# Modulated transformer stack with latent attention, RWKV recurrence and feed-forward blocks

A Trainium2 kernel in Tile, and a series of changes to it. Each change is traced through the code, then its result is given.

The activations lie feature-major as eight [128, 512] tiles, and weights stream through three `wraw` slots into high and low parts for three-term products. The `rwkv` part first builds the mixes and projections, then runs rounds in which letters of `ORDER1` resume generators: `keys`, `feat`, `gram` and `values` per head pair, with `solve` inverting blocks as filler work. Results go through DRAM tiles such as `kd`, `ard`, `bakd`, `vtd` and `dt` into `load`, `load_rest` and `load_inverse`, after which `pre` and `chain` run the recurrence. SBUF and PSUM tiles share slots by tag, for example 22 of `t` and 18 of `s`. The scheduler derives waits from tile accesses, and `tail_in_order` sets `self.nc = _InOrder(self.tc, self.fill)`, so the compute instructions that `rwkv` issues through it go to each engine in written order until `free` replaces it.

## The inputs

The reference program's inputs, by name, type and shape:

~~~text
x: float32 [1, 512, 1024]
c: float32 [1, 1024]
ada_w: float32 [2, 1024, 9216]
ada_b: float32 [2, 9216]
norm_g: float32 [2, 3, 1024]
ffn_w_in: float32 [2, 2, 1024, 5632]
ffn_w_out: float32 [2, 2, 2816, 1024]
final_g: float32 [1024]
rel_table: float32 [32, 16]
mla_w_in: float32 [1, 1024, 672]
mla_q_norm: float32 [1, 384]
mla_w_uq: float32 [1, 384, 1536]
mla_kv_norm: float32 [1, 256]
mla_w_ukv: float32 [1, 256, 2048]
mla_w_out: float32 [1, 1024, 1024]
rwkv_mu: float32 [1, 6, 1024]
rwkv_w_rkv: float32 [1, 3, 1024, 1024]
rwkv_w0: float32 [1, 1024]
rwkv_wd1: float32 [1, 1024, 64]
rwkv_wd2: float32 [1, 64, 1024]
rwkv_a0: float32 [1, 1024]
rwkv_wa1: float32 [1, 1024, 64]
rwkv_wa2: float32 [1, 64, 1024]
rwkv_wg1: float32 [1, 1024, 160]
rwkv_wg2: float32 [1, 160, 1024]
rwkv_k_k: float32 [1, 1024]
rwkv_k_a: float32 [1, 1024]
rwkv_r_k: float32 [1, 16, 64]
rwkv_gn_w: float32 [1, 1024]
rwkv_gn_b: float32 [1, 1024]
rwkv_w_out: float32 [1, 1024, 1024]
moba_w_in: float32 [0, 1024, 3072]
moba_w_out: float32 [0, 1024, 1024]
ret_w_in: float32 [0, 1024, 6144]
ret_gn_w: float32 [0, 2048]
ret_gn_b: float32 [0, 2048]
ret_w_out: float32 [0, 2048, 1024]
~~~

## The kernel

This version passes the check below. Parts that the changes do not touch are left out, as marked.

~~~python
import itertools
from contextlib import ExitStack
import numpy as np
import concourse.bass as bass
import concourse.tile as tile
from concourse import mybir
from concourse._compat import with_exitstack
F32 = mybir.dt.float32
F32R = mybir.dt.float32r
BF16 = mybir.dt.bfloat16
I32 = mybir.dt.int32
AF = mybir.ActivationFunctionType
ALU = mybir.AluOpType
AX = mybir.AxisListType
P = 128
S = 512
SH = S // 2
D = 1024
KT = D // P
NF = 22
NH = 11
NS = 4
GROUPS = (0, 3), (3, 7), (7, 8)
ORDER1 = {0: "kvfvfvkf", 1: "kvfgvfgvkggf", 6: "kvfgvfgkggfz", 7: "AfvggfvgBgfti", 8: "gvgvP0g1Tv0gv1010vCD01"}
ORDER2 = ("0", "1", "0e", "1e", "0e", "e1", "e0", "1e", "0", "1e", "0e", "1", "0e", "", "1", "")
NP = 8
KS = 4
THREE = (0, 0), (0, 1), (1, 0)
EPS = 1e-6
TAGS = {"t": 22, "u": 4, "s": 18, "k": 2, "A": 2, "B": 2, "C": 2, "D": 2}
MLA_ORDER = "sesreqkrvqsvsevqrevrqvvqwovv", "ssleveqvqrrsvqvservqveqrkkvov"
HALF = (slice(0, SH), slice(SH, S))
class _Norm:
    def __init__(self, kern, l, s, kind, tail, srcs=()):
        self.srcs, self.w = srcs, []
        self.k, self.kind, self.tail, self.acc, self.first = kern, kind, tail, None, None
        self.ready, self.sq, self.parts = 0, {}, {0: [], 1: []}
        if kind == "final":
            self.A, self.B = kern.final_g, None
        else:
            kern.mods_until(kern.AB, (l, s))
            self.A, self.B = kern.AB[l, s]
        self.h = None
    def pre(self, k):
        kern, nc = self.k, self.k.nc
        sq = kern.t("sq")
        nc.scalar.activation(sq, kern.x[k], AF.Square)
        if self.acc is None:
            self.acc = sq
        else:
            nc.gpsimd.tensor_tensor(self.acc, self.acc, sq, op=ALU.add)
    def square(self, k, hf):
        if hf == 0:
            self.sq[k] = self.k.t("sqh")
        sq = self.sq[k][:, HALF[hf]]
        self.k.nc.scalar.activation(sq, self.k.x[k][:, HALF[hf]], AF.Square)
        if k == self.tail[-1]:
            self.parts[hf].append(sq)
        else:
            acc = self.acc[:, HALF[hf]]
            self.k.nc.gpsimd.tensor_tensor(acc, acc, sq, op=ALU.add)
# ... lines 62 to 66 left out
    def sums(self, hf):
        self.r = self.k.rstd([self.acc[:, HALF[hf]]] + self.parts[hf], D, 2)
    def scale(self, hf):
        kern, nc = self.k, self.k.nc
        if self.h is None:
# ... lines 72 to 87 left out
    def mixed(self, hf):
# ... lines 89 to 102 left out
        for i in range(KT + 4):
# ... lines 104 to 121 left out
            if i >= 4:
# ... lines 123 to 125 left out
                yield
    def mix(self, n, k, t, pool=False):
        nc, mu = self.k.nc, self.k.mu[:, n, k:k + 1]
        if pool:
# ... lines 130 to 134 left out
    def __init__(self, tc, engine, after=None):
        self.tc, self.engine, self.after = tc, engine, after
# ... lines 137 to 148 left out
    def __getattr__(self, name):
        return getattr(self.nc, name)
class _Weights:
# ... lines 152 to 155 left out
    def load(self):
        if self.srcs:
            src, n = self.srcs.pop(0)
            self.raw.append((self.k.wraw(src.rearrange("p (k f) -> p k f", f=P), n), n))
    def split(self):
        if self.raw:
            self.ready.append(self.k.wsplit(*self.raw.pop(0)))
            self.load()
    def get(self):
        return self.ready.pop(0)
class _Kernel:
    def __init__(self, ctx, tc, a, out):
        self.tc, self.nc, self.a, self.out = tc, tc.nc, a, out
        self.const = ctx.enter_context(tc.tile_pool(name="const", bufs=1))
        self.gp = ctx.enter_context(tc.tile_pool(name="gp", bufs=1))
        self.wp = ctx.enter_context(tc.tile_pool(name="wp", bufs=1))
        self.sm = ctx.enter_context(tc.tile_pool(name="sm", bufs=4))
        self.dp = ctx.enter_context(tc.tile_pool(name="dp", bufs=1, space=bass.MemoryType.DRAM))
        self.pp = ctx.enter_context(tc.tile_pool(name="pp", bufs=1, space=bass.MemoryType.PSUM))
        self.n = 0
        self.filler = iter(())
    def t(self, name, dt=F32):
        self.n += 1
        return self.gp.tile([P, S], dt, name=f"{name}_{self.n}", tag="s", bufs=TAGS["s"])
    def t2(self, name, dt=F32, tag="t"):
        self.n += 1
        return self.gp.tile([P, 2, S], dt, name=f"{name}_{self.n}", tag=tag, bufs=TAGS[tag])
# ... lines 183 to 187 left out
    def ps(self, name, tag):
        self.n += 1
        return self.pp.tile([P, S], F32, name=f"{name}_{self.n}", tag=tag, bufs=TAGS[tag])
    def small(self, name, shape, dt=F32, bufs=4):
        self.n += 1
        return self.sm.tile(list(shape), dt, name=f"{name}_{self.n}", tag=name, bufs=bufs)
    def dram(self, name, shape):
        return self.dp.tile(list(shape), F32, name=name)
    def wraw(self, src, n):
        self.n += 1
        raw = self.wp.tile([P, 8, P], F32, name=f"wraw_{self.n}", tag="wraw", bufs=3)
        self.nc.sync.dma_start(raw[:, :n], src)
        return raw
    def wchunk(self, src, n):
        return self.wsplit(self.wraw(src.rearrange("p (k f) -> p k f", f=P), n), n)
# ... lines 203 to 206 left out
    def whigh(self, raw, n):
        wh = self.wp.tile([P, 8, P], F32R, name=f"wh_{self.n}", tag="wh", bufs=3)
        wl = self.wp.tile([P, 8, P], F32R, name=f"wl_{self.n}", tag="wl", bufs=3)
# ... lines 210 to 213 left out
    def mm3(self, ps, wh, wl, act, first, last, sl=slice(0, S)):
# ... lines 215 to 219 left out
        mm(ps, wl, ah, start=False, stop=last)
    def split(self, src, name, tag="s", rows=slice(0, P), out=None, sl=slice(0, S)):
        nc = self.nc
        hi, lo = out or self.hl(name, tag)
        nc.scalar.activation(hi[rows, sl], src, AF.Copy)
        nc.vector.tensor_tensor(lo[rows, sl], src, hi[rows, sl], op=ALU.subtract)
        return hi, lo
    def project(self, srcs, act, tags, halves=False, w=None):
        ps = [self.ps("pr", tag) for tag in tags]
        w = w or [self.wchunk(x, KT) for x in srcs]
# ... lines 230 to 267 left out
    def drain(self):
        work, self.filler = self.filler, iter(())
        for _ in work:
            pass
# ... lines 272 to 289 left out
    def mod_steps(self, l, s, part):
        nc = self.nc
        j0, j1 = (0, 16) if part == 0 else (16, 24)
        m = self.const.tile([P, j1 - j0], F32, name=f"mod_{l}_{s}_{part}")
# ... lines 294 to 301 left out
        if part == 0:
            A = self.const.tile([P, KT], F32, name=f"A_{l}_{s}")
# ... lines 304 to 310 left out
    def pump(self, n=1):
        for _ in range(n):
            if next(self.mod_work, self) is self:
                break
    def mods_until(self, done, key):
        while key not in done:
            next(self.mod_work)
    def add_x(self, m, ps, g, sl=slice(0, S)):
        x = self.x[m][:, sl]
        self.nc.vector.scalar_tensor_tensor(x, ps[:, sl], g[:, m:m + 1], x, op0=ALU.mult, op1=ALU.add)
    def down(self, chunks, act, key, nxt=None, tail=(), pump=1, tags="ABC"):
        self.mods_until(self.gate, key)
        g = self.gate[key]
# ... lines 324 to 341 left out
        elif nxt:
            w = {m: self.tail_weights(chunks(m), "ts"[m == 7]) for m in tail}
            for hf in range(2):
                for m in tail:
                    ps = self.ps("dn", "ABC"[m % 3])
                    for i, (wh, wl) in enumerate(w[m]):
                        self.mm3(ps, wh, wl, act[i], i == 0, i == total - 1, HALF[hf])
                    self.add_x(m, ps, g, HALF[hf])
# ... lines 350 to 352 left out
    def tail_weights(self, chunks, tag):
        res = []
        for src, n in chunks:
            raw = self.wraw(src.rearrange("p (k f) -> p k f", f=P), n).rearrange("p k f -> p (k f)")
            for k in range(0, n, 4):
                c = (min(k + 4, n) - k) * P
                hi, lo = self.hl("tw", tag)
                self.split(raw[:, k * P:k * P + c], "", out=(hi, lo), sl=slice(0, c))
                res += [(hi[:, i:i + P], lo[:, i:i + P]) for i in range(0, c, P)]
        return res
    def tail_in_order(self, chunks, act, g, total, nxt, tail):
        rkv, l1, l2 = (self.a["rwkv_" + n] for n in ("rkv", "l1", "l2"))
        rest = [rkv[0, m] for m in range(KT)] + [l1[i] for i in range(4)] + [rkv[1, m] for m in range(KT)]
        rest += [l2[0], l2[1]] + [rkv[2, m] for m in range(KT)]
        m, = tail
        W = nxt.W = _Weights(self, chunks(m)[::-1] + [(w, KT) for w in rest])
        W.split()
        W.split()
        w, i = [], total
        for _, n in chunks(m)[::-1]:
            wh, wl = W.get()
            i -= n
            w += [(wh[:, k], wl[:, k], act[i + k]) for k in range(n)]
        self.nc = _InOrder(self.tc, self.fill)
        for hf in range(2):
            ps = self.ps("dn", "C")
            for i, (wh, wl, x) in enumerate(w):
                self.mm3(ps, wh, wl, x, i == 0, i == total - 1, HALF[hf])
                if hf == 1 and i == 2:
                    nxt.sums(0)
                if hf == 1 and i == 5:
                    W.split()
            if hf == 0:
                W.split()
            else:
                nxt.first = nxt.mixed(0)
                next(nxt.first)
            self.add_x(m, ps, g, HALF[hf])
            nxt.square(m, hf)
    def out_chunks(self, w):
        return lambda m: [(w[m], KT)]
# ... lines 394 to 428 left out
            def chunks(m, half=half):
                w = self.a["ffn_out"][l, j, m]
                k0 = half * NH * P
                return [(w[:, k0:k0 + 6 * P], 6), (w[:, k0 + 6 * P:k0 + NH * P], NH - 6)]
# ... lines 433 to 451 left out
    def mla(self, norm, nxt):
        nc, a = self.nc, self.a
        H = 16
# ... lines 455 to 493 left out
        NB = 2
# ... lines 495 to 520 left out
        def qproj(hd):
# ... lines 522 to 538 left out
            yield
        def kproj(pr):
            if pr >= H // 2:
                return
# ... lines 543 to 565 left out
        V = {}
# ... lines 567 to 586 left out
        def scores(hd):
# ... lines 588 to 595 left out
            nc = self.nc
            def products():
                for qt in reversed(range(4)):
                    n = (qt + 1) * P
                    nn = max(n, 256)
                    ts = slice(qt * P, n)
                    s = ps[qt] = self.ps("s", "C")
                    nc.tensor.matmul(s[:, :nn], qh[:, ts], kh[:, :nn], start=True, stop=False)
                    nc.tensor.matmul(s[:, :nn], qh[:, ts], kl[:, :nn], start=False, stop=False)
                    nc.tensor.matmul(s[:, :nn], ql[:, ts], kh[:, :nn], start=False, stop=False)
                    nc.tensor.matmul(s[:, ts], identb, mask, start=False, stop=True)
                    mx[qt] = self.small("mx", [P, 1], bufs=8)
                    nc.vector.reduce_max(mx[qt], s[:, :n], axis=AX.X, negate=True)
                    yield
# ... lines 610 to 620 left out
            return products(), exps(), scales()
        def values(hd):
            nc = self.nc
            pr, par = divmod(hd, 2)
# ... lines 625 to 705 left out
    def rwkv(self, norm, nxt):
        nc, a = self.nc, self.a
        c = self.const
        vec = c.tile([P, 7, KT], F32, name="rw_vec")
        nc.sync.dma_start(vec, a["rwkv_vec"])
        k_k, k_a, r_k, gn_w, gn_b = (vec[:, i] for i in range(5))
        cm = c.tile([P, 6, P], F32, name="rw_cm")
# ... lines 713 to 715 left out
        hsel = c.tile([P, 2], F32, name="rw_hsel")
        nc.sync.dma_start(hsel, a["rwkv_hsel"])
        rest = c.tile([P, KT], F32, name="rw_rest")
# ... lines 719 to 725 left out
        mm, tr = nc.tensor.matmul, nc.tensor.transpose
        def products(ps, w, act, ks=range(KT), sl=slice(0, S)):
            for k in ks:
                self.mm3(ps, w[0][:, k], w[1][:, k], act[k], k == 0, k == KT - 1, sl)
        def mixes(n, out):
            t = {}
            for k in range(KT + 3):
                if k < KT:
                    t[k] = self.t("xm")
                    norm.mix(n, k, t[k], pool=k % 2 == 0)
                if 2 <= k < KT + 2:
                    nc.scalar.activation(out(k - 2)[0], t[k - 2], AF.Copy)
                if k > 2:
                    hi, lo = out(k - 3)
                    nc.vector.tensor_tensor(lo, t[k - 3], hi, op=ALU.subtract)
                yield
        def tiles(small):
            t = {}
            def get(k):
                if k not in t:
                    t[k] = self.hl("xs", "s" if k in small else "t")
                return t[k]
            return get
# ... lines 749 to 755 left out
        w = [W.get() for _ in range(2)]
        xr = norm.xs
        for k in range(KT):
            while norm.ready <= k:
                next(first)
            for m in range(2):
                products(ps[m], w[m], xr, [k], HALF[0])
            if k == 0:
                second = norm.mixed(1)
                next(second)
            if k == 4:
                W.split()
        w.append(W.get())
        products(ps[2], w[2], xr, sl=HALF[0])
        for _ in second:
            pass
        for k in range(KT):
            for m in range(2):
                products(ps[m], w[m], xr, [k], HALF[1])
        W.split()
        products(ps[2], w[2], xr, sl=HALF[1])
        xw, xa, xg, xk, xv = (tiles(ks) for ks in ((), range(3, 8), range(3, 6), range(3, 8), ()))
        todo = itertools.chain(mixes(3, xw), mixes(4, xa))
        for m in range(3):
            nc.scalar.activation(rv[m], ps[m], AF.Copy)
        for m in range(3, KT):
            p, w = self.ps("pr", "AB"[m % 2]), W.get()
            W.split()
            products(p, w, xr)
            for _ in range(4):
                next(todo)
            nc.scalar.activation(rv[m], p, AF.Copy)
        todo = itertools.chain(todo, mixes(5, xg))
        def ones_ext():
            hi, lo = self.hl("l", "t")
            free.gpsimd.memset(hi[64:P].bitcast(F32), 1.0)
            free.gpsimd.memset(lo[64:P].bitcast(F32), 0.0)
            return hi, lo
        def low(n, x, do):
            p, w = self.ps("low", "C"), W.get()
            W.split()
            products(p, w, [x(i) for i in range(KT)])
            for _ in range(do):
                next(todo, None)
            return p
        p = low(0, xw, 8)
        th = self.t("tanh")
        nc.scalar.activation(th[lo64], p[lo64], AF.Tanh)
        tw = self.split(th[lo64], "", rows=lo64, out=ones_ext())
        p = low(1, xa, 5)
        ua = self.split(p[lo64], "", rows=lo64, out=ones_ext())
        todo = itertools.chain(todo, mixes(1, xk))
        sg = []
        for i in range(2):
            p = low(2 + i, xg, 6)
            t = self.t("sg")
            nc.scalar.activation(t, p, AF.Sigmoid)
            sg.append(self.split(t, "sg", "t"))
        def token_major(src, dst, tag):
            ps = self.ps("tm", tag)
            for i in range(4):
                tr(ps[:, i * P:(i + 1) * P], src[:, i * P:(i + 1) * P], self.ident)
            nc.scalar.activation(dst, ps.rearrange("p (i h f) -> p i h f", i=4, h=2), AF.Copy)
        vtd = self.dram("vtd", (KT, S, P))
        bakd = self.dram("bakd", (KT, 2, 64, 4, 2, 3 * 64))
        vd = self.dram("vd", (KT, P, S))
        kfd = self.dram("kfd", (KT, P, S))
        xs = [xk(k) for k in range(KT)]
        for m in range(KT):
            p, w = self.ps("pr", "AB"[m % 2]), W.get()
            W.split()
            if m == 0:
                for _ in range(3):
                    next(todo, None)
                todo = itertools.chain(todo, mixes(2, xv))
            products(p, w, xs)
            t = self.t("kf")
            nc.scalar.activation(t, p, AF.Copy)
            nc.sync.dma_start(kfd[m], t)
            next(todo, None)
        wh, wl = (w.rearrange("p k f -> p (k f)") for w in W.get())
        W.split()
        sig = [[], []]
        for hf in range(2):
            fs = slice(hf * S, (hf + 1) * S)
            for tt in range(4):
                ts = slice(tt * P, (tt + 1) * P)
                if tt % 2 == 0:
                    two = self.t2("sig")
                sig[hf].append(two[:, tt % 2])
                p = self.ps("z", "AB"[tt % 2])
                mm(p, tw[0][:, ts], wh[:, fs], start=True, stop=False)
                mm(p, tw[0][:, ts], wl[:, fs], start=False, stop=False)
                mm(p, tw[1][:, ts], wh[:, fs], start=False, stop=True)
                nc.scalar.activation(sig[hf][tt], p, AF.Sigmoid)
        wh, wl = W.get()
        W.split()
        for _ in todo:
            pass
        xs = [xv(k) for k in range(KT)]
        ap = [self.t2("a") for _ in range(KT // 2)]
        av = [ap[m // 2][:, m % 2] for m in range(KT)]
        for m in range(KT):
            p = self.ps("a", "CD"[m % 2])
            self.mm3(p, wh[:, m], wl[:, m], ua, True, True)
            nc.scalar.activation(av[m], p, AF.Sigmoid)
        ard = self.dram("ard", (KT, P, 2 * S))
        rd = self.dram("rd", (KT, P, S))
        kd = self.dram("kd", (KT, P, S))
        rkd = self.dram("rkd", (KT, P, S))
        du = self.dram("du", (3, 64, 2, 32, 32))
        dl = self.dram("dl", (3, 64, 32, 32))
        dt = self.dram("dt", (3, 64, 2, 32, 32))
        dlo = self.dram("dlo", (3, 64, 32, 32))
        gc = {}
        def spread(src8, scale=1.0):
            ex = self.t("ex")
            nc.scalar.activation(ex.rearrange("p (h f) -> p h f", h=8), src8.unsqueeze(2).to_broadcast([P, 8, 64]),
                                 AF.Copy, scale=scale)
            return ex
        def units(t):
            return t.rearrange("p a (c f) -> p (a c) f", f=P)
        e8 = lambda t: t.rearrange("p (c f) -> p c f", c=8)
        def turned(src, dst):
            for i in range(4):
                q = slice(i * P, (i + 1) * P)
                tr(dst[:, q], src[:, q], self.ident)
        def head_sums(src, dst, mm=nc.tensor.matmul):
            for i in range(4):
                mm(dst[:, 2 * i:2 * i + 2], src[:, i * P:(i + 1) * P], hsel, start=True, stop=True)
        Bbs = [units(self.t2("Bb")) for _ in range(2)]
        for t in Bbs:
            nc.gpsimd.memset(t, 0.0)
        class Pair:
            pass
        pairs = {m: Pair() for m in range(KT)}
        def values():
            v = None
            for m in range(KT):
                ps = self.ps("pr", "A")
                w = W.get()
                W.split()
                products(ps, w, xs, range(4))
                yield
                if m:
                    values_turned(m - 1, v)
                products(ps, w, xs, range(4, 6))
                yield
                products(ps, w, xs, range(6, 8))
                v = self.t("v")
                nc.scalar.activation(v, ps, AF.Copy)
                nc.sync.dma_start(vd[m], v)
                yield
            values_turned(m, v)
            yield
        def values_turned(m, v):
            tm = self.t("tm").rearrange("p (i h f) -> p i h f", i=4, h=2)
            token_major(v, tm, "D")
            nc.sync.dma_start(vtd[m].rearrange("(i p) f -> p i f", p=P), tm.rearrange("p i h f -> p i (h f)"))
        def keys(m):
            f = pairs[m]
            f.kf = self.t("kf")
            nc.sync.dma_start(f.kf, kfd[m])
            yield
            f.kk, f.sq = self.t("kk"), self.t("sq")
            nc.scalar.activation(f.kk, f.kf, AF.Copy, scale=k_k[:, m:m + 1])
            nc.scalar.activation(f.sq, f.kk, AF.Square)
            yield
        def feat(m):
            f, col = pairs[m], slice(m, m + 1)
            ss = self.ps("ss", "B")
            head_sums(f.sq, ss, mm)
            cum = self.ps("cum", "B")
            for tt in range(4):
                mm(cum[:, tt * P:(tt + 1) * P], sig[m // 4][tt][:, (m % 4) * P:(m % 4 + 1) * P], tri,
                   start=True, stop=True)
            v8 = self.small("v8", [P, 8])
            nc.vector.tensor_scalar(v8, ss[:, 0:8], 1e-24, None, op0=ALU.max)
            f.G, f.Gi, f.km = self.t("G"), self.t("Gi"), self.t("km")
            nc.scalar.activation(f.G, cum, AF.Exp)
            nc.scalar.activation(f.Gi, cum, AF.Exp, scale=-1.0)
            nc.scalar.activation(f.km, av[m], AF.Identity, scale=k_a[:, col], bias=rest[:, col])
            ex = spread(self.rsqrt(v8, 8), -1.0)
            gc[m] = self.small("gc", [P, 8], bufs=8)
            nc.vector.tensor_copy(gc[m], e8(f.G)[:, :, 63])
            f.AR, ag = self.t2("AR"), self.t("ag")
            nc.gpsimd.tensor_tensor(ag, av[m], f.Gi, op=ALU.mult)
            nc.gpsimd.tensor_tensor(f.AR[:, 1], rv[m], f.G, op=ALU.mult)
            yield
            nc.vector.tensor_tensor(f.km, f.km, f.kf, op=ALU.mult)
            nc.gpsimd.tensor_tensor(f.kf, rv[m], f.km, op=ALU.mult)
            nc.sync.dma_start(rkd[m], f.kf)
            nc.gpsimd.tensor_tensor(f.km, f.km, f.Gi, op=ALU.mult)
            nc.sync.dma_start(kd[m], f.km)
            yield
            rn = self.ps("rn", "A")
            turned(ex, rn)
            nc.vector.tensor_tensor(f.kk, f.kk, rn, op=ALU.mult)
            nc.vector.scalar_tensor_tensor(f.sq, f.kk, -1.0, ag, op0=ALU.mult, op1=ALU.mult)
            f.Bb = Bbs[m % 2]
            for hh in range(2):
                r = slice(hh * 64, hh * 64 + 64)
                nc.scalar.activation(f.Bb[r, :, r], e8(f.sq)[r], AF.Copy)
            kk8, G8, A8 = e8(f.kk), e8(f.G), e8(f.AR[:, 0])
            nc.gpsimd.tensor_tensor(A8[:, :, 1:64], kk8[:, :, 1:64], G8[:, :, 0:63], op=ALU.mult)
            nc.gpsimd.tensor_copy(A8[:, :, 0:1], kk8[:, :, 0:1])
            nc.sync.dma_start(ard[m].rearrange("p (i f) -> p i f", i=2), f.AR)
            yield
        def gram(m):
            f = pairs[m]
            LT, MB = self.t("LT"), self.t("MB")
            LT8 = e8(LT)
            for hf in range(2):
                cs = slice(hf * 4, hf * 4 + 4)
                gp4 = self.ps("gram", "C").rearrange("p (c f) -> p c f", c=4)
                for c in range(4):
                    mm(gp4[:, c].rearrange("p (i f) -> p i f", i=2), f.Bb[:, hf * 4 + c],
                       f.AR[:, :, (hf * 4 + c) * 64:(hf * 4 + c + 1) * 64], start=True, stop=True)
                nc.vector.tensor_tensor(LT8[:, cs], gp4[:, :, 0:64], bc4(strict, 64), op=ALU.mult)
                nc.vector.tensor_tensor(e8(MB)[:, cs], gp4[:, :, 64:P], bc4(incl, 64), op=ALU.mult)
            g, pl, last = group(m)
            for hh in range(2):
                u = slice(pl * 16 + hh * 8, pl * 16 + hh * 8 + 8)
                for b in range(2):
                    r, q = (slice(i + b * 32, i + b * 32 + 32) for i in (hh * 64, 0))
                    nc.sync.dma_start(du[g, u, b].rearrange("c j t -> j c t"), LT8[r, :, q])
                nc.sync.dma_start(dl[g, u].rearrange("c j t -> j c t"), LT8[hh * 64:hh * 64 + 32, :, 32:64])
            if last:
                inverse[g] = solve(g)
                if g < 2:
                    next(inverse[g])
            nc.sync.dma_start(rd[m], MB)
            yield
            self.n += 1
            bak = self.gp.tile([P, 4, 2, 3, 64], F32, name=f"bak_{self.n}", tag="k", bufs=TAGS["k"])
            token_major(f.km, bak[:, :, :, 2], "D")
            yield
            token_major(f.AR[:, 0], bak[:, :, :, 1], "D")
            yield
            token_major(f.sq, bak[:, :, :, 0], "C")
            for hh in range(2):
                for c2 in range(2):
                    nc.sync.dma_start(bakd[m, hh, :, :, c2],
                                      bak[c2 * 64:c2 * 64 + 64, :, hh].rearrange("j i s f -> j i (s f)"))
            yield
        def group(m):
            g = next(g for g, (b, e) in enumerate(GROUPS) if b <= m < e)
            return g, m - GROUPS[g][0], m == GROUPS[g][1] - 1
        def solve(g):
            square = lambda n, tag="t": self.t2(n, F32, tag).rearrange("p a (i j) -> p (a i) j", j=32)
            units = 16 * (GROUPS[g][1] - GROUPS[g][0])
            n2 = 2 * units
            L, U, T = square("L")[0:units], square("U", "u")[0:n2], square("T", "u")[0:n2]
            nc.gpsimd.memset(T, 0.0)
            nc.gpsimd.memset(T.rearrange("p i j -> p (i j)")[:, 0:1024:33], 1.0)
            nc.sync.dma_start(L, dl[g, 0:units])
            nc.sync.dma_start(U, du[g, 0:units].rearrange("u b j t -> (u b) j t"))
            yield
            tt = (nc.gpsimd if g else nc.vector).tensor_tensor
            for j in range(31):
                n = 31 - j
                w = self.small("w", [P, 256], bufs=2)[0:n2, 0:n * (j + 1)].rearrange("p (i m) -> p i m", i=n)
                tt(w, U[:, j, j + 1:32].unsqueeze(2).to_broadcast([n2, n, j + 1]),
                                        T[:, j, 0:j + 1].unsqueeze(1).to_broadcast([n2, n, j + 1]), op=ALU.mult)
                yield
                t = T[:, j + 1:32, 0:j + 1]
                tt(t, t, w, op=ALU.add)
                if j == 12:
                    Lc = square("Lc")[0:units]
                    nc.scalar.activation(Lc, L.rearrange("p j i -> p i j"), AF.Copy)
                    nc.sync.dma_start(dlo[g, 0:units], Lc)
                if j < 30:
                    yield
            nc.sync.dma_start(dt[g, 0:units].rearrange("u b i j -> (u b) i j"), T)
            yield
        blocks = {}
        def block(name, p, n):
            key = name, p % n
            if key not in blocks:
                blocks[key] = units(self.t2(name))
                nc.gpsimd.memset(blocks[key], 0.0)
            return blocks[key]
        def load(p):
            f = Pair()
            f.Kb, f.VT, f.AT, f.Td, f.Lo = (block(n, p, 3 if n == "VT" else 2) for n in ("Kb", "VT", "AT", "Td", "Lo"))
            f.AR, f.R, f.MK = self.t2("AR"), self.t2("R"), units(self.t2("MK"))
            nc.sync.dma_start(f.AR, ard[p].rearrange("p (i f) -> p i f", i=2))
            for hh in range(2):
                r = slice(hh * 64, hh * 64 + 64)
                nc.sync.dma_start(f.Kb[r, :, r], e8(kd[p])[r])
            return f
        def load_rest(p, f):
            tok = lambda t: t[p].rearrange("(c j) f -> j c f", c=8)
            self.n += 1
            f.bak = self.gp.tile([P, 8, 3, 64], F32, name=f"bak_{self.n}", tag="k", bufs=TAGS["k"])
            nc.sync.dma_start(f.bak.rearrange("p c s f -> p (c s f)"), bakd[p].rearrange("h j i c f -> (h j) (i c f)"))
            nc.sync.dma_start(f.R[:, 0], rd[p])
            for hh in range(2):
                r = slice(hh * 64, hh * 64 + 64)
                nc.sync.dma_start(f.VT[r, :, r], tok(vtd)[:, :, r])
        def place(f):
            copy = lambda dst, src: nc.scalar.activation(dst, src, AF.Copy)
# ... lines 1058 to 1065 left out
        def load_inverse(p, f):
            g, pl, _ = group(p)
            for hh in range(2):
                u = slice(pl * 16 + hh * 8, pl * 16 + hh * 8 + 8)
                for b in range(2):
                    r = slice(hh * 64 + b * 32, hh * 64 + b * 32 + 32)
                    nc.sync.dma_start(f.Td[r, :, r], dt[g, u, b].rearrange("c i j -> i c j"))
                nc.sync.dma_start(f.Lo[hh * 64 + 32:hh * 64 + 64, :, hh * 64:hh * 64 + 32],
                                  dlo[g, u].rearrange("c i j -> i c j"))
        def pre(f):
            AR, Kb, Td, Lo, AT, MK = f.AR, f.Kb, f.Td, f.Lo, f.AT, f.MK
            R = f.R.rearrange("p i (c f) -> p c i f", f=64)
            four = lambda t: t.rearrange("p (c f) -> p c f", c=4)
            def each(w, x, name, tag):
                ps = self.ps(name, tag)
                for c in range(4):
                    mm(ps[:, c * P:(c + 1) * P], w[:, c], x[:, c], start=True, stop=True)
                return ps
            def steps(hf):
                cs, tag = slice(hf * 4, hf * 4 + 4), "C"
                A1, A2, TM, LK, LKT = (self.t(n) for n in ("A1", "A2", "TM", "LK", "LKT"))
                gp4 = four(self.ps("gram2", tag))
                for c in range(4):
                    q = slice((hf * 4 + c) * 64, (hf * 4 + c + 1) * 64)
                    mm(gp4[:, c].rearrange("p (i f) -> p i f", i=2), Kb[:, hf * 4 + c], AR[:, :, q],
                       start=True, stop=True)
                yield
                nc.vector.tensor_tensor(LK.rearrange("p (c h f) -> p c h f", c=4, h=2),
                                        gp4[:, :, 0:64].unsqueeze(2).to_broadcast([P, 4, 2, 64]),
                                        mlak.rearrange("p (h f) -> p h f", h=2).unsqueeze(1)
                                        .to_broadcast([P, 4, 2, 64]), op=ALU.mult)
                nc.vector.tensor_tensor(MK[:, cs, 0:64], gp4[:, :, 64:P], bc4(incl, 64), op=ALU.mult)
                yield
                lt = self.ps("lkt", tag)
                for c in range(4):
                    tr(lt[:, c * P:(c + 1) * P], LK[:, c * P:(c + 1) * P], self.ident)
                yield
                nc.scalar.activation(LKT, lt, AF.Copy)
                yield
                a1 = self.ps("a1", tag)
                for c in range(4):
                    mm(four(a1)[:, c].rearrange("p (i f) -> p i f", i=2), Td[:, hf * 4 + c], R[:, hf * 4 + c],
                       start=True, stop=True)
                yield
                nc.scalar.activation(A1, a1, AF.Copy)
                yield
                a2 = each(Lo[:, cs], four(A1), "a2", tag)
                yield
                nc.scalar.activation(A2, a2, AF.Copy)
                yield
                a3 = each(Td[:, cs], four(A2), "a3", tag)
                yield
                nc.vector.tensor_tensor(TM, a3, A1, op=ALU.add)
                yield
                q1 = four(each(four(LKT), four(TM), "q1", tag))
                yield
                nc.vector.tensor_tensor(MK[:, cs], q1, MK[:, cs], op=ALU.add)
                yield
                q2 = four(each(AT[:, cs], four(TM), "q2", tag))
                yield
                nc.vector.tensor_tensor(R[:, cs, 0], q2[:, :, 0:64],
                                        AR[:, 1, HALF[hf]].rearrange("p (c f) -> p c f", c=4), op=ALU.add)
                nc.vector.tensor_tensor(R[:, cs, 1], q2[:, :, 64:P], bc4(eye, 64), op=ALU.add)
                yield
            return [steps(hf) for hf in range(2)]
        def chain(p, f):
            f.y = self.t("y")
            ST = None
            for hf in range(2):
                ys = self.ps("ys", "A")
                for ci in range(4):
# ... lines 1137 to 1148 left out
                    if c < 7:
                        SN = turn[:, q]
                        tr(SN, sb, self.ident)
                        ST = self.small("st", [P, P])
# ... lines 1153 to 1163 left out
        def post_steps(p, y, v, rk, raw):
# ... lines 1165 to 1196 left out
            yield
            nc.vector.scalar_tensor_tensor(y, y, gn_w[:, col], rb, op0=ALU.mult, op1=ALU.mult)
            nc.vector.tensor_tensor(v, y, v, op=ALU.add)
            yield
# ... lines 1201 to 1203 left out
            yield
            nc.vector.scalar_tensor_tensor(v, v, gn_b[:, col], g, op0=ALU.add, op1=ALU.mult)
            o[p] = self.split(v, "o", "u" if p in (0, 1, 5, 6) else "t")
            yield
        pending = []
        def settle():
            for g in pending:
                next(g, None)
            pending.clear()
        def run(*gens):
            for g in gens:
                if next(g, self) is not self:
                    pending.append(g)
        none, tiles, inverse = iter(()), {}, {}
        for _ in keys(0):
            pass
        vs = values()
        for i in range(KT + 1):
            work = {"v": vs, "k": keys(i + 1) if i + 1 < KT else none,
                    "f": feat(i) if i < KT else none, "g": gram(i - 1) if 0 < i <= KT else none}
            if i == 8:
                halves = work["0"], work["1"] = pre(tiles[0])
            for n, x in enumerate(ORDER1.get(i, ORDER1[1])):
                if n == 0 and i == 4:
                    self.filler = inverse[0]
                if x == "t":
                    self.drain()
                elif x == "T":
                    self.filler = inverse[1]
                elif x == "i":
                    load_inverse(0, tiles[0])
                elif x == "P":
                    for _ in place(tiles[0]):
                        pass
                elif x in "AC":
                    tiles["AC".index(x)] = load("AC".index(x))
                elif x in "BD":
                    load_rest("BD".index(x), tiles["BD".index(x)])
                elif x in "01":
                    settle()
                    run(work[x])
                elif x == "z":
                    for name in ("Kb", "Td", "Lo"):
                        block(name, 0, 2)
                else:
                    next(work[x], None)
                    settle()
        for _ in range(7):
# ... lines 1252 to 1257 left out
        for p in range(NP):
            if p:
                end = post(p - 1, tiles.pop(p - 1).y)
            if p + 1 < NP:
                moves = place(tiles[p + 1])
                if p == 0:
                    load_inverse(1, tiles[1])
                work = pre(tiles[p + 1])
            if p + 2 < NP:
                tiles[p + 2] = load(p + 2)
                load_rest(p + 2, tiles[p + 2])
            if p == NP - 1:
                self.nc = nc = free
                mm, tr = nc.tensor.matmul, nc.tensor.transpose
            for n, (o_, _) in enumerate(zip(ORDER2, chain(p, tiles[p]))):
                if p == 0 and n == 0:
                    self.filler = itertools.chain(inverse[1], inverse[2])
                settle()
                if n % 2:
                    next(moves, None)
                run(*(end if x == "e" else work[int(x)] for x in o_))
            settle()
            if p in (1, 5):
                for _ in inverse[p // 2 + (p == 1)]:
                    pass
            if p + 2 < NP:
                load_inverse(p + 2, tiles[p + 2])
        for _ in post(NP - 1, tiles.pop(NP - 1).y):
            pass
        self.reload_x(xd)
        nx = nxt((5, 6, 7))
        self.down(self.out_chunks(a["rwkv_out"]), o, (1, 1), nx, (5, 6, 7), tags="CBA")
        return nx
    def setup(self):
        nc, a = self.nc, self.a
        c = self.const
        self.AB, self.gate = {}, {}
        self.mod_work = itertools.chain.from_iterable(
            self.mod_steps(l, s, p) for l in range(2) for s in range(3) for p in range(2) if (l, s, p) != (0, 0, 0))
        self.new_x()
        for i in range(KT // 2):
            nc.sync.dma_start(self.xt[i], a["x"][2 * i:2 * i + 2].rearrange("k p s -> p k s"))
        self.cact = c.tile([P, D], F32, name="cact")
        nc.sync.dma_start(self.cact, bass.AP(tensor=a["c"].tensor, offset=a["c"].offset, ap=[[0, P], [1, D]]))
        self.ident = c.tile([P, P], F32, name="ident")
        nc.gpsimd.dma_start(self.ident, a["ident"])
        self.ada_b = c.tile([P, 2, 72], F32, name="ada_b")
        nc.gpsimd.dma_start(self.ada_b, a["ada_b"])
        self.norm_g = c.tile([P, 2, 3, KT], F32, name="norm_g")
        nc.gpsimd.dma_start(self.norm_g, a["norm_g"])
        self.final_g = c.tile([P, KT], F32, name="final_g")
        nc.gpsimd.dma_start(self.final_g, a["final_g"])
        self.mu = c.tile([P, 6, KT], F32, name="rw_mu")
        nc.gpsimd.dma_start(self.mu, a["rwkv_mu"])
        self.ones = c.tile([P, 1], F32, name="ones")
        nc.vector.memset(self.ones, 1.0)
    def start(self):
        nc, a, c = self.nc, self.a, self.const
        norm = _Norm.__new__(_Norm)
        A, B, m = (c.tile([P, n], F32, name=name) for name, n in (("A_0_0", KT), ("B_0_0", KT), ("mod_0_0_0", 16)))
        one_b = c.tile([P, KT], F32, name="one_b")
        nc.gpsimd.tensor_scalar(one_b, self.ada_b[:, 0, 8:16], 1.0, None, op0=ALU.add)
        def mods(k, part):
            for j in part:
                raw = self.t2("ada", F32, "u").rearrange("p a s -> p (a s)")
                nc.sync.dma_start(raw, a["ada_w"][0, j])
                self.nc.vector.scalar_tensor_tensor(raw, raw, 1.0, self.cact, op0=ALU.mult, op1=ALU.mult,
                                                    accum_out=m[:, j:j + 1])
                col = slice(k, k + 1)
                if j >= 8:
                    self.nc.vector.scalar_tensor_tensor(A[:, col], m[:, j:j + 1], one_b[:, col],
                                                        self.norm_g[:, 0, 0, col], op0=ALU.add, op1=ALU.mult)
                else:
                    self.nc.vector.tensor_tensor(B[:, col], m[:, col], self.ada_b[:, 0, col], op=ALU.add)
# ... lines 1332 to 1397 left out
def kernel_body(ctx: ExitStack, tc: tile.TileContext, a: dict, out: bass.AP, stop: int = 99):
    _Kernel(ctx, tc, a, out).build(stop)
def _blocks(w):
    K, M = w.shape
# ... lines 1402 to 1405 left out
def _lay(i):
# ... lines 1407 to 1450 left out
    pad = lambda w, n: np.concatenate([w, np.zeros((D, n - w.shape[1]), w.dtype)], 1)
    l1 = [pad(i["rwkv_wd1"][0], P), pad(i["rwkv_wa1"][0], P), pad(i["rwkv_wg1"][0], 2 * P)]
    o["rwkv_l1"] = _blocks(np.concatenate(l1, 1)).reshape(4, P, D)
    l2 = [i["rwkv_wd2"][0], i["rwkv_w0"], np.zeros((63, D), np.float32),
          i["rwkv_wa2"][0], i["rwkv_a0"], np.zeros((63, D), np.float32)]
    o["rwkv_l2"] = np.concatenate(l2, 0).reshape(2, P, D)
    o["rwkv_g2"] = _blocks(np.concatenate([i["rwkv_wg2"][0], np.zeros((96, D), np.float32)], 0)).reshape(KT, P, 2 * P)
    o["rwkv_rkv"] = np.stack([_blocks(i["rwkv_w_rkv"][0, n]).reshape(KT, P, D) for n in range(3)])
# ... lines 1459 to 1461 left out
    tri = np.where(same & (p <= m), -np.exp(-0.5), 0.0)
    mlm = np.where(m < 64, pc < mc, pc <= mc)
    o["rwkv_cm"] = np.stack([tri, mlm, same & (pc < mc), same, same / 64.0, pc == m], 1).astype(np.float32)
    o["rwkv_hsel"] = (p // 64 == np.arange(2)[None, :]).astype(np.float32)
    return {k: np.ascontiguousarray(v) for k, v in o.items()}
def kernel(**inputs):
    import concourse.bacc as _bacc
    from concourse.bass_utils import run_bass_kernel_spmd as _run
    lay = _lay({k: np.asarray(v) for k, v in inputs.items()})
    nc = _bacc.Bacc("TRN2", target_bir_lowering=False, num_devices=1)
    arrays, args = {}, {}
    for name, v in lay.items():
        arrays[f"in_{name}_dram"] = v
        args[name] = nc.dram_tensor(f"in_{name}_dram", v.shape, mybir.dt.from_np(v.dtype), kind="ExternalInput").ap()
    out = nc.dram_tensor("out_0_dram", (KT, P, S), F32, kind="ExternalOutput").ap()
    with tile.TileContext(nc) as tc:
        kernel_body(tc, args, out)
    r = _run(nc, [arrays], core_ids=[0])
    return np.ascontiguousarray(r.results[0]["out_0_dram"].reshape(D, S).T)[None]
~~~

## The check

Each version is built for the chip and then run in the instruction-level simulator with its race detector on. The run must end, and the outputs must be finite and agree with the reference within bounds. A version can fail by a data race (a PSUM bank conflict among them), a semaphore race, a deadlock, NaN or inf, wrong values, a read of memory that it has not written, or a refusal by the build. The simulator fills memory that was never written with NaN and refuses most reads of bytes that still belong to an earlier tile. Tile gives a tile its slot at its first write; tiles of one tag take their slots in the order in which the code first writes them, while other ready work may be reordered; a deadlock over slots is found when the kernel is built.

## Change 1, to the kernel above

~~~diff
--- before.py
+++ after.py
@@ -21,7 +21,7 @@
 NH = 11
 NS = 4
 GROUPS = (0, 3), (3, 7), (7, 8)
-ORDER1 = {0: "kvfvfvkf", 1: "kvfgvfgvkggf", 6: "kvfgvfgkggfz", 7: "AfvggfvgBgfti", 8: "gvgvP0g1Tv0gv1010vCD01"}
+ORDER1 = {0: "kvfvfvkf", 1: "kvfgvfgvkggf", 4: "kvfgvfgkggf", 5: "kvfgvfgkggf", 6: "zkvfgvfgkggf", 7: "AfvgBgfvggfti", 8: "gvgv0P1vg0v1vgT0v1v0101CD"}
 ORDER2 = ("0", "1", "0e", "1e", "0e", "e1", "e0", "1e", "0", "1e", "0e", "1", "0e", "", "1", "")
 NP = 8
 KS = 4
@@ -1033,7 +1033,7 @@
             key = name, p % n
             if key not in blocks:
                 blocks[key] = units(self.t2(name))
-                nc.gpsimd.memset(blocks[key], 0.0)
+                nc.vector.memset(blocks[key], 0.0)
             return blocks[key]
         def load(p):
             f = Pair()
~~~

The change reorders rounds 4 to 8 of `ORDER1`, moving `values` steps later and `load_rest(0)` and the block creation earlier, and puts the block memsets on the vector engine. Two things are to be checked: whether `bak` tiles of `gram` and `load_rest` get their two `k` slots in the new order, and whether the `pre` step issued before `place(tiles[0])` reads only data already loaded.

Tag `k` has two slots. The late first writes come in this order: `gram(5)` in round 6, `load_rest(0)` at `B` in round 7, `gram(6)` at the next `g`, `gram(7)` at the second `g` of round 8, `load_rest(1)` at `D`. `gram(4)` and `gram(5)` issue their `bakd` stores at their fourth `g`, in rounds 5 and 6, before `B`. `load_rest(0)` keeps one slot until `place(tiles[0])` at `P`. The other passes from `gram(6)`, stored at the fourth `g` of round 7, to `gram(7)`, stored at the fourth `g` of round 8, ahead of `load_rest(1)` at `D`. Two slots suffice, and each release is written before the first write that needs it.

The `0` before `P` resumes `steps(0)` once, and the `P` branch does not call `settle`. That segment ends after four `mm` calls on `Kb` and `AR`. `load(0)` at `A` filled both from `kd[0]` and `ard[0]`, which `feat(0)` stored in round 0, `Kb` over the zeros written at `z`. `Td`, `R` and `AT` are first read in later segments, after `place(tiles[0])` has run to its end.

The vector memsets find their `t` slots as well. `ap[0]`, `ap[1]`, `ap[2]` and both `sig[0]` tiles are last read by round 5 and cover `L`, `Lc` and the three blocks of `z`. At `A`, `VT` takes the slot of pair 5's `AR`, and `AT` one of those of `L` and `Lc`, of which one is unused or returns after a scalar copy or a store. Before `C`, 27 `v` letters have ended the `xv` reads.

Verdict: it passes the check.

Result: the version passed the check.

## Change 2, to the kernel above

~~~diff
--- before.py
+++ after.py
@@ -21,7 +21,7 @@
 NH = 11
 NS = 4
 GROUPS = (0, 3), (3, 7), (7, 8)
-ORDER1 = {0: "kvfvfvkf", 1: "kvfgvfgvkggf", 6: "kvfgvfgkggfz", 7: "AfvggfvgBgfti", 8: "gvgvP0g1Tv0gv1010vCD01"}
+ORDER1 = {0: "kvfvfvkf", 1: "kvfgvfgvkggf", 5: "kfvggfgvgkf", 6: "zkfvggfgvgkf", 7: "AfvggBfvggfti", 8: "Pvg0g1vg0g1v0101vTCD"}
 ORDER2 = ("0", "1", "0e", "1e", "0e", "e1", "e0", "1e", "0", "1e", "0e", "1", "0e", "", "1", "")
 NP = 8
 KS = 4
@@ -1033,7 +1033,7 @@
             key = name, p % n
             if key not in blocks:
                 blocks[key] = units(self.t2(name))
-                nc.gpsimd.memset(blocks[key], 0.0)
+                (nc.gpsimd if p else nc.vector).memset(blocks[key], 0.0)
             return blocks[key]
         def load(p):
             f = Pair()
~~~

The change reorders rounds 5 to 8 of `ORDER1`, creating the `Kb`, `Td` and `Lo` blocks at the start of round 6, and moves pair 0's block memsets to the vector engine. Two things are to be checked: whether the `v` letters still carry `values` through its last `vtd` write, and whether the earlier blocks find `t` slots that need no later work to free them.

`values` yields three times for each of eight `m` and once after the last `values_turned(m, v)`, so it needs 25 resumptions. The `v` letters are three in round 0, three in each of rounds 1 to 4, two in each of rounds 5 to 7 and four in round 8: 3 + 12 + 6 + 4 = 25. The twenty-fifth stands before `T` and issues the `vtd[7]` store. Its reader, `load_rest(7, ...)`, is called at `p` = 5 of the later loop.

Five tiles under `t` have their last printed read before `z`: `ap[0]` in `feat(1)`, `ap[1]` and both tiles of `sig[0]` in `feat(3)`, and `ap[2]` in the first step of `feat(5)`, round 5. The tiles added since are `L` and `Lc` of `solve(0)`, then `Kb`, `Td` and `Lo`, also five. From pair 2 to pair 6, each pair's `AR` takes the slot of the pair two before, which `gram` has finished reading. At `A`, `VT` takes the slot of pair 5's `AR`, and `AT` one of those of `L` and `Lc`, of which one is unused or returns after a scalar copy or a store. The vector memsets therefore wait only for reads that are written ahead of them, on TensorE, ScalarE, GpSimd or by DMA.

Verdict: it passes the check.

Result: the version passed the check.

## Change 3, on top of change 1

~~~diff
--- before.py
+++ after.py
@@ -21,7 +21,7 @@
 NH = 11
 NS = 4
 GROUPS = (0, 3), (3, 7), (7, 8)
-ORDER1 = {0: "kvfvfvkf", 1: "kvfgvfgvkggf", 4: "kvfgvfgkggf", 5: "kvfgvfgkggf", 6: "zkvfgvfgkggf", 7: "AfvgBgfvggfti", 8: "gvgv0P1vg0v1vgT0v1v0101CD"}
+ORDER1 = {0: "kvfvfvkf", 1: "kvfgvfgvkggf", 4: "kvfgvfgkggf", 5: "kvfgvfgkggf", 6: "zkvfgvfgkggf", 7: "AfvgBgfvgfti", 8: "gvgv0P1vg0v1vgT0v1v0101CD"}
 ORDER2 = ("0", "1", "0e", "1e", "0e", "e1", "e0", "1e", "0", "1e", "0e", "1", "0e", "", "1", "")
 NP = 8
 KS = 4
~~~

The change removes one `g` from round 7 of `ORDER1`, so that `gram(6)` is advanced one time fewer. Two things are to be checked: whether `gram(6)` still runs every step through its `bakd[6]` stores before `load_rest(6)` reads them, and whether the `k` slots of `bak` are still released in time for `gram(7)` and `load_rest(1)`.

`gram` has four `yield`s, and its fourth segment holds `token_major(f.sq, bak[:, :, :, 0], "C")` and the four stores into `bakd[m, hh, :, :, c2]`. Round 7 runs `gram(6)`, and `AfvgBgfvgfti` holds three `g`. Round 8 builds a new `work` whose `"g"` is `gram(7)`, so the generator for pair 6 is dropped at its third `yield`. None of its four stores is issued, and the slice `bakd[6]` is never written. `load_rest(6, ...)`, called at `p` = 4, copies all of that slice into its `bak`.

The `bak` of `gram(6)` is written in the second and third segments and has no later accessor, so its `k` slot returns after the copy from `f.AR[:, 0]`. `gram(7)` takes it at the second `g` of round 8 and stores it at the fourth, ahead of `load_rest(1)` at `D`. The slots hold, and the build goes through.

The run then reaches the load of `bakd[6]` and reads NaN-filled memory. A chip would read whatever that DRAM held and give wrong values for pair 6.

Verdict: it produces NaN or inf.

Result: the version produced NaN or inf.

~~~text
NonfiniteError: bakd_11849 has 196608 nan elements, 100%
~~~

## Change 4, on top of change 2

~~~diff
--- before.py
+++ after.py
@@ -20,14 +20,14 @@
 NF = 22
 NH = 11
 NS = 4
-GROUPS = (0, 3), (3, 7), (7, 8)
-ORDER1 = {0: "kvfvfvkf", 1: "kvfgvfgvkggf", 5: "kfvggfgvgkf", 6: "zkfvggfgvgkf", 7: "AfvggBfvggfti", 8: "Pvg0g1vg0g1v0101vTCD"}
+GROUPS = (0, 2), (2, 6), (6, 8)
+ORDER1 = {0: "Kvfvfvkf", 1: "Kvfgvfgvkggf", 5: "Kvfggfvgkgf", 6: "vfggfvgkgfz", 7: "tAifvggTfvggBf", 8: "vgPvg0g1v0g1vg0101CD"}
 ORDER2 = ("0", "1", "0e", "1e", "0e", "e1", "e0", "1e", "0", "1e", "0e", "1", "0e", "", "1", "")
 NP = 8
 KS = 4
 THREE = (0, 0), (0, 1), (1, 0)
 EPS = 1e-6
-TAGS = {"t": 22, "u": 4, "s": 18, "k": 2, "A": 2, "B": 2, "C": 2, "D": 2}
+TAGS = {"t": 25, "u": 4, "s": 18, "k": 2, "A": 2, "B": 2, "C": 2, "D": 2}
 MLA_ORDER = "sesreqkrvqsvsevqrevrqvvqwovv", "ssleveqvqrrsvqvservqveqrkkvov"
 HALF = (slice(0, SH), slice(SH, S))
 class _Norm:
@@ -1005,7 +1005,7 @@
             square = lambda n, tag="t": self.t2(n, F32, tag).rearrange("p a (i j) -> p (a i) j", j=32)
             units = 16 * (GROUPS[g][1] - GROUPS[g][0])
             n2 = 2 * units
-            L, U, T = square("L")[0:units], square("U", "u")[0:n2], square("T", "u")[0:n2]
+            L, U, T = (square(x, "tu"[x != "L" and g > 0])[0:n] for x, n in (("L", units), ("U", n2), ("T", n2)))
             nc.gpsimd.memset(T, 0.0)
             nc.gpsimd.memset(T.rearrange("p i j -> p (i j)")[:, 0:1024:33], 1.0)
             nc.sync.dma_start(L, dl[g, 0:units])
@@ -1215,16 +1215,18 @@
                 if next(g, self) is not self:
                     pending.append(g)
         none, tiles, inverse = iter(()), {}, {}
-        for _ in keys(0):
+        key = [keys(m) for m in range(KT)] + [none] * 3
+        for _ in key[0]:
             pass
+        next(key[1])
         vs = values()
         for i in range(KT + 1):
-            work = {"v": vs, "k": keys(i + 1) if i + 1 < KT else none,
+            work = {"v": vs, "K": key[i + 2], "k": key[i + 1],
                     "f": feat(i) if i < KT else none, "g": gram(i - 1) if 0 < i <= KT else none}
             if i == 8:
                 halves = work["0"], work["1"] = pre(tiles[0])
             for n, x in enumerate(ORDER1.get(i, ORDER1[1])):
-                if n == 0 and i == 4:
+                if n == 0 and i == 3:
                     self.filler = inverse[0]
                 if x == "t":
                     self.drain()
@@ -1277,8 +1279,8 @@
                     next(moves, None)
                 run(*(end if x == "e" else work[int(x)] for x in o_))
             settle()
-            if p in (1, 5):
-                for _ in inverse[p // 2 + (p == 1)]:
+            if p in (0, 4):
+                for _ in inverse[1 + p // 4]:
                     pass
             if p + 2 < NP:
                 load_inverse(p + 2, tiles[p + 2])
@@ -1300,15 +1302,15 @@
         self.cact = c.tile([P, D], F32, name="cact")
         nc.sync.dma_start(self.cact, bass.AP(tensor=a["c"].tensor, offset=a["c"].offset, ap=[[0, P], [1, D]]))
         self.ident = c.tile([P, P], F32, name="ident")
-        nc.gpsimd.dma_start(self.ident, a["ident"])
+        nc.scalar.dma_start(self.ident, a["ident"])
         self.ada_b = c.tile([P, 2, 72], F32, name="ada_b")
-        nc.gpsimd.dma_start(self.ada_b, a["ada_b"])
+        nc.scalar.dma_start(self.ada_b, a["ada_b"])
         self.norm_g = c.tile([P, 2, 3, KT], F32, name="norm_g")
-        nc.gpsimd.dma_start(self.norm_g, a["norm_g"])
+        nc.scalar.dma_start(self.norm_g, a["norm_g"])
         self.final_g = c.tile([P, KT], F32, name="final_g")
-        nc.gpsimd.dma_start(self.final_g, a["final_g"])
+        nc.scalar.dma_start(self.final_g, a["final_g"])
         self.mu = c.tile([P, 6, KT], F32, name="rw_mu")
-        nc.gpsimd.dma_start(self.mu, a["rwkv_mu"])
+        nc.scalar.dma_start(self.mu, a["rwkv_mu"])
         self.ones = c.tile([P, 1], F32, name="ones")
         nc.vector.memset(self.ones, 1.0)
     def start(self):
@@ -1468,7 +1470,7 @@
     import concourse.bacc as _bacc
     from concourse.bass_utils import run_bass_kernel_spmd as _run
     lay = _lay({k: np.asarray(v) for k, v in inputs.items()})
-    nc = _bacc.Bacc("TRN2", target_bir_lowering=False, num_devices=1)
+    nc = _bacc.Bacc("TRN2", target_bir_lowering=False, num_devices=1, dynamic_dma_scratch_size=1024)
     arrays, args = {}, {}
     for name, v in lay.items():
         arrays[f"in_{name}_dram"] = v
~~~

The change regroups `GROUPS`, starts `keys` earlier, puts group 0's `U` and `T` under tag `t` with 25 slots, cuts the DMA scratch to 1024 and moves constant loads to the scalar queue. Two things are to be checked: whether the larger `t` tag and smaller scratch fit SBUF and the remaining DMAs, and whether `U`, `T`, `L` and `Lc` find slots without a cyclic wait.

A `t` tile is [P, 2, S] in float32, 4,096 bytes per partition, so three more slots cost 12,288 bytes. The Trainium skill, in "SBUF — State Buffer", gives the DMA-descriptor scratch as 16 KiB per partition; cutting it to 1,024 returns 15,360 bytes, more than the tag takes. That scratch serves software descriptors, used by DMAs issued from GpSimd. The five constant loads on `nc.gpsimd` become `nc.scalar.dma_start`, and the round DMAs use `nc.sync`; both queues generate descriptors in hardware.

`xv`, `sg`, `sig`, `ap`, `Bbs` and two `AR` fit the 22 slots of the version it starts from in round 1. Here three more exist, and `feat(1)` releases `ap[0]`: four slots for `T`, `L`, `U` and later `Lc` of `solve(0)`, which `gram(1)` starts in round 2. By round 6 `sig[0]`, `ap[1]` and `ap[2]` return four more, for `solve(1)`'s `L` and the blocks `Kb`, `Td` and `Lo`. `solve(1)` needs two `u` slots only in round 6; the version it starts from obtained two in round 3. In round 7 `t` drains `solve(0)` before `A` needs slots. `inverse[1]` and `inverse[2]` are run out at `p` = 0 and `p` = 4, before `load_inverse(2, ...)` and `load_inverse(6, ...)`. Each release is written before the tile that needs it.

Verdict: it passes the check.

Result: the version passed the check.

## Change 5, on top of change 2

~~~diff
--- before.py
+++ after.py
@@ -852,7 +852,7 @@
         W.split()
         for _ in todo:
             pass
-        xs = [xv(k) for k in range(KT)]
+        xs = [xk(k) for k in range(KT)]
         ap = [self.t2("a") for _ in range(KT // 2)]
         av = [ap[m // 2][:, m % 2] for m in range(KT)]
         for m in range(KT):
~~~

The change builds the `xs` list used by `values` from `xk` instead of `xv`. Two things are to be checked: whether the activations multiplied by the `rkv[2]` weights are the mix that the value projection requires, and whether the `xk` tiles under tags `s` and `t` can stay live through `values` without starving later first writes of slots.

`mixes(1, xk)` uses column 1 of `mu` and `mixes(2, xv)` column 2, while the last eight weights in `rest` are `rkv[2, m]`. `values` would multiply them by the key mix, so `vd` and `vtd` would be wrong. That fault shows only in a run.

`xk` is `tiles(range(3, 8))`: five high/low pairs under `s`, ten of 18 slots, now live until the last product of `values` in round 8. In round 1 `feat(1)` comes to `ex` with the other eight held by `sq` of pair 0, `kf`, `kk`, `sq`, `G`, `Gi` and `km` of pair 1, and `kf` of pair 2.

`kk` and `G` wait for `rn`, turned from `ex`. `ag` follows `ex` under `s`, and on GpSimd the multiplications that let `kf` and `Gi` go stand behind `ag`; `sq` of pair 1 also needs `ag`. `LT` and `MB` follow `ex` too, so `gram(0)` keeps both `C` slots and cannot turn `sq` of pair 0. `km` and the next `kf` have readers in round 2. No slot returns, and the build deadlocks.

Verdict: it deadlocks.

Result: the version deadlocked.

~~~text
DeadlockException: Deadlock detected!
Tile wraw_1854_12537 (needed by I-12538, InstDMACopy from kernel.py::199) is waiting for a slot of tag 'wraw' of pool 'wp' (bufs=3); all of that tag's slots are held by wraw_1784_12215, wraw_1806_12293, wraw_1825_12388.
Tile ex_1834_12432 (needed by I-12433, InstActivation from kernel.py::140) is waiting for a slot of tag 's' of pool 'gp' (bufs=18); all of that tag's slots are held by G_1829_12414, Gi_1830_12415, kf_1804_12286, kf_1823_12381, kk_1820_12365, km_1831_12416, sq_1803_12283, sq_1821_12366, xsh_1715_11781, xsh_1722_11824, xsh_1725_11830, xsh_1727_11834, xsh_1729_11838, xsl_1716_11782, xsl_1723_11825, xsl_1726_11831, xsl_1728_11835, xsl_1730_11839.
[cut]
~~~

## Change 6, on top of change 4

~~~diff
--- before.py
+++ after.py
@@ -852,7 +852,7 @@
         W.split()
         for _ in todo:
             pass
-        xs = [xv(k) for k in range(KT)]
+        xs = [xk(k) for k in range(KT)]
         ap = [self.t2("a") for _ in range(KT // 2)]
         av = [ap[m // 2][:, m % 2] for m in range(KT)]
         for m in range(KT):
~~~

The change makes `values` take its activations from `xk` rather than `xv`, in the version with 25 `t` slots. Two things are to be checked: whether the `s` slots suffice with `xk` tiles 3 to 7 live until `values` ends and `kf` loaded early, and whether `vd` and `vtd` receive `rkv[2]` applied to the mix the reference uses.

`xk` puts tiles 3 to 7 under `s`, five high/low pairs and ten of the 18 slots. `values` now reads them for every `m`, so they stay until round 8. Before round 0, `key[0]` runs to its end and `next(key[1])` loads one more `kf`; `K` then loads the `kf` of pair 2. With `G`, `Gi` and `km` of `feat(0)` this makes `kf`, `kk`, `sq` of pair 0, two further `kf` and three more: eight. All 18 are held when `feat(0)` comes to `ex`.

`kk` and `G` are last read after `rn` exists, and `rn` is turned from `ex`. `ag` follows `ex` under `s`. On GpSimd the products that finish `Gi` and `kf` of pair 0 are written behind `ag`, and `sq` is overwritten from `ag`. `km` waits for `gram(0)`, the other two `kf` for `feat(1)` and `feat(2)`. The wait closes on `ex` itself, and the build deadlocks.

The second place also fails: `rkv[2]` would meet mix 1 instead of `mixes(2, xv)`, giving wrong `vd` and `vtd`. The deadlock at build time comes first.

Verdict: it deadlocks.

Result: the version deadlocked.

~~~text
DeadlockException: Deadlock detected!
Tile wraw_1826_12390 (needed by I-12391, InstDMACopy from kernel.py::199) is waiting for a slot of tag 'wraw' of pool 'wp' (bufs=3); all of that tag's slots are held by wraw_1771_12165, wraw_1784_12215, wraw_1807_12295.
Tile ex_1816_12339 (needed by I-12340, InstActivation from kernel.py::140) is waiting for a slot of tag 's' of pool 'gp' (bufs=18); all of that tag's slots are held by G_1811_12321, Gi_1812_12322, kf_1801_12280, kf_1804_12286, kf_1805_12288, kk_1802_12282, km_1813_12323, sq_1803_12283, xsh_1715_11781, xsh_1722_11824, xsh_1725_11830, xsh_1727_11834, xsh_1729_11838, xsl_1716_11782, xsl_1723_11825, xsl_1726_11831, xsl_1728_11835, xsl_1730_11839.
If the tiles on a line above must be live at the same time, raise bufs= for their tag or give some of them another tag.
[cut]
~~~

## Change 7, on top of change 1

~~~diff
--- before.py
+++ after.py
@@ -21,7 +21,7 @@
 NH = 11
 NS = 4
 GROUPS = (0, 3), (3, 7), (7, 8)
-ORDER1 = {0: "kvfvfvkf", 1: "kvfgvfgvkggf", 4: "kvfgvfgkggf", 5: "kvfgvfgkggf", 6: "zkvfgvfgkggf", 7: "AfvgBgfvggfti", 8: "gvgv0P1vg0v1vgT0v1v0101CD"}
+ORDER1 = {0: "kvfvfvkf", 1: "kvfgvfgvkggf", 6: "kvfgvfgkggfz", 7: "AfvggfvgBgfti", 8: "gvgvP0g1Tv0gv1010vCD01"}
 ORDER2 = ("0", "1", "0e", "1e", "0e", "e1", "e0", "1e", "0", "1e", "0e", "1", "0e", "", "1", "")
 NP = 8
 KS = 4
~~~

The change restores the original `ORDER1` string while the memsets in `block` stay on the vector engine. Two things are to be checked: whether no vector memset of a block waits for a `t` slot that only later vector work can release, and whether each block is zeroed before `load`, `load_rest`, `load_inverse` and `place` fill its parts.

Vector memsets come at `z` (`Kb`, `Td`, `Lo`), at `A` (`VT`, `AT`), at `C` (five) and later for the third `VT`. Before `z`, `ap[0]`, `ap[1]`, `ap[2]` and both `sig[0]` tiles have their last reads written: five slots for `L`, `Lc` and three blocks. Before `A`, all four `g` of round 6 have finished `gram(5)`, whose `AR` slot serves `VT`. `L` is read last by the scalar copy into `Lc`, and `Lc` by the `dlo` store, so one of that pair's two slots is unused or returns without vector work; it serves `AT`. Before `C`, 27 `v` letters have passed, and the products of `values` end at the twenty-fourth, so the eight `xv` tiles are released. The third `VT` finds a slot among those that `Bbs` and the last `AR` tiles leave, whose reads in `gram` are written before `C`. No memset waits for later vector work.

`block` issues the memset when it creates the tile and keeps it in `blocks`. `load` gets its five tiles there before its `Kb` DMAs, and `load_rest`, `load_inverse` and `place` receive the finished `f`. Each part is written after the memset of the same tile, so the tracked dependency orders them.

Verdict: it passes the check.

Result: the version passed the check.

## Change 8, on top of change 1

~~~diff
--- before.py
+++ after.py
@@ -774,7 +774,7 @@
                 products(ps[m], w[m], xr, [k], HALF[1])
         W.split()
         products(ps[2], w[2], xr, sl=HALF[1])
-        xw, xa, xg, xk, xv = (tiles(ks) for ks in ((), range(3, 8), range(3, 6), range(3, 8), ()))
+        xw, xa, xg, xv, xk = (tiles(ks) for ks in ((), range(3, 8), range(3, 6), range(3, 8), ()))
         todo = itertools.chain(mixes(3, xw), mixes(4, xa))
         for m in range(3):
             nc.scalar.activation(rv[m], ps[m], AF.Copy)
~~~

The change swaps the tag choices of `xk` and `xv`, so `xk` lies wholly under `t` and `xv` tiles 3 to 7 lie under `s`. Two things are to be checked: whether eight `xk` tiles get `t` slots beside the other live mixes, and whether the `s` slots suffice for `keys`, `feat`, `gram` and `pre` while `values` holds its `xv` tiles.

`xw` is `tiles(())`, eight tiles under `t`, last read by the products of `low(0, xw, 8)`. Only after that call is `mixes(1, xk)` put into `todo`, so the eight slots of `xw` return for the eight `xk` tiles. The loop that stores `kfd[m]` then ends the use of `xk`, and this place holds.

`xv` is now `tiles(range(3, 8))`: five high/low pairs under `s`. `values` reads them for each `m` into round 8, which leaves eight of 18 slots. In round 1 `feat(1)` needs a slot for `ex` while these eight are taken: `sq` of pair 0, `kf`, `kk`, `sq`, `G`, `Gi`, `km` of pair 1, and `kf` of pair 2.

`G` and `kk` need `rn`, which is turned from `ex`. `ag` comes after `ex` in the tag, and GpSimd reaches the products that end `kf` and `Gi` only after `ag`; `sq` of pair 1 is rewritten from `ag` too. `LT` and `MB` also come after `ex`, so both `C` slots of `gram(0)` stay full and `sq` of pair 0 is not turned. `km` and the second `kf` belong to round 2. Every release waits for `ex`: a deadlock.

Verdict: it deadlocks.

Result: the version deadlocked.

~~~text
DeadlockException: Deadlock detected!
Tile wraw_1854_12537 (needed by I-12538, InstDMACopy from kernel.py::199) is waiting for a slot of tag 'wraw' of pool 'wp' (bufs=3); all of that tag's slots are held by wraw_1782_12213, wraw_1806_12293, wraw_1825_12388.
Tile ex_1834_12432 (needed by I-12433, InstActivation from kernel.py::140) is waiting for a slot of tag 's' of pool 'gp' (bufs=18); all of that tag's slots are held by G_1829_12414, Gi_1830_12415, kf_1804_12286, kf_1823_12381, kk_1820_12365, km_1831_12416, sq_1803_12283, sq_1821_12366, xsh_1755_12074, xsh_1761_12115, xsh_1767_12155, xsh_1783_12215, xsh_1785_12219, xsl_1756_12075, xsl_1762_12116, xsl_1768_12156, xsl_1784_12216, xsl_1786_12220.
[cut]
~~~

## Change 9, on top of change 4

~~~diff
--- before.py
+++ after.py
@@ -20,14 +20,14 @@
 NF = 22
 NH = 11
 NS = 4
-GROUPS = (0, 2), (2, 6), (6, 8)
-ORDER1 = {0: "Kvfvfvkf", 1: "Kvfgvfgvkggf", 5: "Kvfggfvgkgf", 6: "vfggfvgkgfz", 7: "tAifvggTfvggBf", 8: "vgPvg0g1v0g1vg0101CD"}
+GROUPS = (0, 3), (3, 7), (7, 8)
+ORDER1 = {0: "Kvfvfvkf", 1: "Kvfgvfgvkggf", 5: "Kvfggfvgkgf", 6: "zvfggfvggkf", 7: "AfvggBfvggfti", 8: "vgv0g1vg0g1Pv0101TCD"}
 ORDER2 = ("0", "1", "0e", "1e", "0e", "e1", "e0", "1e", "0", "1e", "0e", "1", "0e", "", "1", "")
 NP = 8
 KS = 4
 THREE = (0, 0), (0, 1), (1, 0)
 EPS = 1e-6
-TAGS = {"t": 25, "u": 4, "s": 18, "k": 2, "A": 2, "B": 2, "C": 2, "D": 2}
+TAGS = {"t": 22, "u": 4, "s": 18, "k": 3, "A": 2, "B": 2, "C": 2, "D": 2}
 MLA_ORDER = "sesreqkrvqsvsevqrevrqvvqwovv", "ssleveqvqrrsvqvservqveqrkkvov"
 HALF = (slice(0, SH), slice(SH, S))
 class _Norm:
@@ -1005,7 +1005,7 @@
             square = lambda n, tag="t": self.t2(n, F32, tag).rearrange("p a (i j) -> p (a i) j", j=32)
             units = 16 * (GROUPS[g][1] - GROUPS[g][0])
             n2 = 2 * units
-            L, U, T = (square(x, "tu"[x != "L" and g > 0])[0:n] for x, n in (("L", units), ("U", n2), ("T", n2)))
+            L, U, T = square("L")[0:units], square("U", "u")[0:n2], square("T", "u")[0:n2]
             nc.gpsimd.memset(T, 0.0)
             nc.gpsimd.memset(T.rearrange("p i j -> p (i j)")[:, 0:1024:33], 1.0)
             nc.sync.dma_start(L, dl[g, 0:units])
@@ -1226,7 +1226,7 @@
             if i == 8:
                 halves = work["0"], work["1"] = pre(tiles[0])
             for n, x in enumerate(ORDER1.get(i, ORDER1[1])):
-                if n == 0 and i == 3:
+                if n == 0 and i == 4:
                     self.filler = inverse[0]
                 if x == "t":
                     self.drain()
@@ -1279,8 +1279,8 @@
                     next(moves, None)
                 run(*(end if x == "e" else work[int(x)] for x in o_))
             settle()
-            if p in (0, 4):
-                for _ in inverse[1 + p // 4]:
+            if p in (1, 5):
+                for _ in inverse[p // 2 + (p == 1)]:
                     pass
             if p + 2 < NP:
                 load_inverse(p + 2, tiles[p + 2])
~~~

The change restores the original `GROUPS`, 22 `t` slots and `u` tags in `solve`, gives `k` three slots, and reorders rounds 6 to 8, keeping the early `keys` and small DMA scratch. Two things are to be checked: whether the `pre` steps ahead of `place(tiles[0])` need nothing it writes, and whether `z` blocks, `L` and `Lc` find `t` slots without a cyclic wait.

Round 8 reaches `P` after `v g v 0 g 1 v g 0 g 1`. Each `0` or `1` runs one segment and the following `settle` a second one, so before `P` half 0 has run four segments and half 1 three. They read `Kb`, `AR`, `mlak`, `incl` and their own `LK`. `load(0)` at `A` filled `Kb` and `AR` from DRAM, `Kb` over the zeros of `z`. The fifth segment, which reads `Td` and `R`, follows `P`, and `AT` comes later still.

With 22 `t` slots, five tiles have their last reads written before `z` in round 6: `ap[0]`, `ap[1]`, `ap[2]` and both of `sig[0]`. They cover `L` and `Lc` of `solve(0)` and the three blocks. At `A`, `VT` takes the slot of pair 5's `AR`, and `AT` one of those of `L` and `Lc`, of which one is unused or returns after a scalar copy or a store. `R` at `B` takes that of `Bbs[0]`, last read by `gram(6)`. The other slot of `L` and `Lc`, whose copy and store are filler work of round 5, serves the `AR` of `load(0)`; in round 7 the first `f` reads `sig[1]` and `ap[3]` for the last time, and two of these three slots serve the `AR` of `feat(7)` and the `L` that `gram(6)` starts. `Lc` of `solve(1)` is filler work set at `T`, after the twenty-fifth `v`, when every `xv` product is written. None of these `t` tiles waits for a release written behind it.

Verdict: it passes the check.

Result: the version passed the check.
